# Three-branch sequence mixer block with merge, convolutional gated FFN, final norm

A Trainium2 kernel in Tile, and a series of changes to it. Each change is traced through the code, then its result is given.

The kernel first records its operations, apart from those that `load_consts` issues directly, in a `Plan`: each op lists the buffers it reads and writes, and `Plan.op` turns these into dependencies and into one first-write queue per buffer tag. `Plan.schedule` then simulates five engines, picks ready ops by priority, and gives a buffer a slot only when its tag has a free one and the buffer is next in its queue. `run` emits the ops in the order of their simulated starts, with one tile tag per slot. Large products run as seven block products per `Quad`, accumulated in PSUM banks x, y and z, with each operand split into a high and a low F32R part. Results go from stage to stage through DRAM buffers or as SBUF tiles: projections, three branches, gated sum, merge, FFN, and a last normalisation that is stored to `self.out`.

## The inputs

The reference program's inputs, by name, type and shape:

~~~text
x: float32 [1, 1024, 1024]
norm_mix: float32 [1, 1024]
w_in: float32 [1, 1024, 10768]
ssd_conv_w: float32 [1, 4, 1536]
ssd_conv_b: float32 [1, 1536]
ssd_dt_bias: float32 [1, 16]
ssd_a_log: float32 [1, 16]
ssd_d: float32 [1, 16]
ssd_norm: float32 [1, 1024]
lru_conv_w: float32 [1, 4, 1024]
lru_conv_b: float32 [1, 1024]
lru_w_a: float32 [1, 4, 256, 256]
lru_b_a: float32 [1, 1024]
lru_w_i: float32 [1, 4, 256, 256]
lru_b_i: float32 [1, 1024]
lru_lambda: float32 [1, 1024]
w_branch: float32 [1, 3, 1024, 1024]
w_o: float32 [1, 1024, 1024]
norm_ffn: float32 [1, 1024]
ffn_w_in: float32 [1, 1024, 6144]
ffn_conv_w: float32 [1, 3, 3072]
ffn_conv_b: float32 [1, 3072]
ffn_w_out: float32 [1, 3072, 1024]
norm_final: float32 [1024]
~~~

## The kernel

This version passes the check below. Parts that the changes do not touch are left out, as marked.

~~~python
import heapq
import numpy as np
import concourse.bass as bass
import concourse.tile as tile
from concourse import mybir
F32 = mybir.dt.float32
F32R = mybir.dt.float32r
AF = mybir.ActivationFunctionType
ALU = mybir.AluOpType
PSUM = bass.MemoryType.PSUM
DRAM = bass.MemoryType.DRAM
P = 128
T = 1024
D = 1024
KT = D // P
H = 512
NF = 24
EPS = 1e-6
W = H + 4
O = 4
SLOTS = {
    "E": 8,
# ... lines 23 to 30 left out
PSUMS = ("pd", "pc", "ch", "ps")
TABLES = {AF.Exp: ("exp",), AF.Sigmoid: ("sig",), AF.Tanh: ("exp", "sig"), AF.Silu: ("silu",),
          AF.Gelu_apprx_tanh: ("gelu",), AF.Sqrt: ("sqrt",), AF.Ln: ("ln",)}
class Buf:
    def __init__(self, name, tag, shape, dt):
        self.name, self.tag, self.shape, self.dt = name, tag, list(shape), dt
        self.t = None
        self.ops = 0
        self.writer = None
        self.readers = []
        self.slot = None
# ... lines 42 to 44 left out
class Plan:
    def __init__(self):
        self.ops = []
        self.queues = {}
    def buf(self, name, tag, shape=(P, W), dt=F32):
        return Buf(name, tag, shape, dt)
    def op(self, engs, fn, r=(), w=(), prio=0.0, table=None):
        o = Op()
        o.engs, o.fn, o.prio, o.table = engs, fn, prio, table
        o.lock = "DVE" in engs and len({id(b) for b in r if b.tag in PSUMS}) == 0
        o.idx = len(self.ops)
        o.deps, o.alloc, o.bufs = set(), [], []
        for b in r:
            assert b.writer is not None, b.name
            o.deps.add(b.writer)
        for b in w:
            if b.writer is None and b.tag is not None:
                o.alloc.append(b)
                self.queues.setdefault(b.tag, []).append(b)
            if b.writer is not None:
                o.deps.add(b.writer)
            o.deps.update(b.readers)
        for b in r:
            b.readers.append(o.idx)
        for b in w:
            b.writer = o.idx
            b.readers = []
        for b in {id(b): b for b in list(r) + list(w)}.values():
            b.ops += 1
            o.bufs.append(b)
        o.deps.discard(o.idx)
        self.ops.append(o)
        return o
    SWAP = 5.0
    LAG = {"PE": 0.2, "ACT": 0.16, "DVE": 0.14, "POOL": 0.1, "DMA": 0.0}
    def lag(self, a, engs):
        if a == "PE" and "PE" in engs:
            return 0.0
        return self.LAG[a] + (0.12 if "PE" in engs else 0.0)
    def schedule(self, slots):
        ops = self.ops
        for o in ops:
            o.left, o.succ, o.ready, o.eng = len(o.deps), [], 0.0, None
        for o in ops:
            for d in o.deps:
                ops[d].succ.append(o)
        free = {t: [(0.0, s) for s in range(n)] for t, n in slots.items()}
        head = {t: 0 for t in self.queues}
        engines = ("PE", "ACT", "DVE", "POOL", "DMA")
        ready = {e: [] for e in engines}
        busy = {e: 0.0 for e in engines}
        table = None
        port = 0.0
        events = [0.0]
        pend = []
        done = []
        live = {}
        def offer(o):
            for e in o.engs:
                heapq.heappush(ready[e], (o.prio, o.idx))
        for o in ops:
            if not o.left:
                offer(o)
        n_done = 0
        t = 0.0
        while events:
            t = heapq.heappop(events)
            while done and done[0][0] <= t:
                _, _, o = heapq.heappop(done)
                n_done += 1
                for b in o.bufs:
                    b.ops -= 1
                    if b.ops == 0 and b.tag is not None:
                        free[b.tag].append((o.end, b.slot))
                for s in o.succ:
                    s.left -= 1
                    s.ready = max(s.ready, o.end + self.lag(o.eng, s.engs))
                    if not s.left:
                        if s.ready <= t:
                            offer(s)
                        else:
                            heapq.heappush(pend, (s.ready, s.idx))
                            heapq.heappush(events, s.ready)
            while pend and pend[0][0] <= t:
                offer(ops[heapq.heappop(pend)[1]])
            for e in engines:
                if busy[e] > t:
                    continue
                skipped, pick = [], None
                while ready[e]:
                    item = heapq.heappop(ready[e])
                    o = ops[item[1]]
                    if o.eng is not None:
                        continue
                    need = {}
                    ok = not (port > t and (e == "POOL" or (e == "DVE" and o.lock)))
                    for b in o.alloc:
                        k = need.get(b.tag, 0)
                        q = self.queues[b.tag]
                        if len(free[b.tag]) <= k or q[head[b.tag] + k] is not b:
                            ok = False
                            break
                        need[b.tag] = k + 1
                    if not ok:
                        skipped.append(item)
                        continue
                    if pick is None:
                        pick = (item, o)
                        if e != "ACT" or o.table is None or table in o.table:
                            break
                        continue
                    if o.table is None or table in o.table:
                        if item[0] < pick[0][0] + 4.0:
                            skipped.append(pick[0])
                            pick = (item, o)
                            break
                    skipped.append(item)
                    if item[0] > pick[0][0] + 4.0:
                        break
                if e == "DVE" and pick and pick[1].lock and "POOL" in pick[1].engs and busy["POOL"] <= t:
                    keep = []
                    while ready[e] and ready[e][0][0] < pick[0][0] + self.SWAP:
                        item = heapq.heappop(ready[e])
                        o = ops[item[1]]
                        if o.eng is not None:
                            continue
                        keep.append(item)
                        if not o.lock and not o.alloc:
                            keep.pop()
                            keep.append(pick[0])
                            pick = (item, o)
                            break
                    skipped += keep
                for item in skipped:
                    heapq.heappush(ready[e], item)
                if pick is None:
                    continue
                o = pick[1]
                for b in o.alloc:
                    head[b.tag] += 1
                    fl = free[b.tag]
                    fl.sort()
                    b.slot = fl.pop(0)[1]
                dur = o.engs[e]
                if e == "ACT" and o.table is not None and table not in o.table:
                    dur += 1.3
                    table = o.table[0]
                o.eng, o.start, o.end = e, t, t + dur
                if e == "POOL" or (e == "DVE" and o.lock):
                    port = t + dur
                busy[e] = t + dur
                if e == "DMA":
# ... lines 197 to 199 left out
                heapq.heappush(events, busy[e])
        assert n_done == len(ops), [
            (o.idx, o.engs, [b.name for b in o.bufs]) for o in ops if o.eng is None][:5]
        return sorted(ops, key=lambda o: (o.start, o.idx))
def fap(ap, n):
    return ap
class K:
    def __init__(self, tc, ins, out):
        self.tc, self.nc, self.i, self.out = tc, tc.nc, ins, out
        self.pl = Plan()
        self.now = 0.0
        self.nconv = 0
    def act(self, out, in_, func=AF.Copy, r=(), w=(), n=H, prio=None, scale=None, bias=None):
        kw = {}
        dur = 0.093 + 0.000833 * n
        def fn(e):
            kw = {}
            if scale is not None:
                kw["scale"] = scale() if callable(scale) else scale
            if bias is not None:
                kw["bias"] = bias() if callable(bias) else bias
            e.activation(out(), in_(), func, **kw)
        dur += 0.093 * ((scale is not None and callable(scale)) + (bias is not None))
        return self.pl.op({"ACT": dur}, fn, r, w, self.now if prio is None else prio, TABLES.get(func))
    def vec(self, fn, r, w, n=H, prio=None, pool=False, fast=False, dur=None):
        d = dur if dur else 0.07 + (0.00055 if fast else 0.00105) * n
        engs = {"DVE": d}
        if pool and not any(b.tag in PSUMS for b in list(r) + list(w)):
            engs["POOL"] = 0.15 + 0.0021 * n
        return self.pl.op(engs, fn, r, w, self.now if prio is None else prio)
    def gps(self, fn, r, w, n=H, prio=None):
        return self.pl.op({"POOL": 0.15 + 0.0021 * n}, fn, r, w, self.now if prio is None else prio)
    def pe(self, fn, dur, r, w, prio=None):
        return self.pl.op({"PE": dur}, fn, r, w, self.now if prio is None else prio)
    def dma(self, out, in_, r, w, kb=256, prio=None):
        self.pl.op({"DMA": max(0.46, kb / 360.0)}, lambda e: e.dma_start(out(), in_()), r, w,
                   self.now if prio is None else prio)
    def E(self, name, tag="E"):
        return self.pl.buf(name, tag)
    def R(self, name, tag, n=H):
        return self.pl.buf(name, tag, (P, n), F32R)
    def PS(self, name, tag="pc"):
        return self.pl.buf(name, tag, (P, H))
    def dram(self, name):
        b = self.pl.buf(name, None)
        b.t = self.dpool.tile([P, H], F32, name=name)
        return b
    def store(self, d, src, prio=None):
        self.dma(lambda: d.t, lambda: src.t[:, O:], [src], [d], prio=prio)
    def load(self, name, tag, d, prio=None):
        b = self.E(name, tag)
        self.dma(lambda: b.t[:, O:], lambda: d.t, [d], [b], prio=prio)
        return b
    def load_in(self, name, tag, ap, prio=None):
        b = self.E(name, tag)
        n = 1
        for s in ap.shape[1:]:
            n *= s
        assert n <= H
        self.dma(lambda: b.t[:, O : O + n], lambda: ap, [], [b], kb=n / 2, prio=prio)
        return b
    OPS = ("B11", "B21", "T1", "T2", "T3", "T4", "B22")
    def build_set(self, raws, order, name, prio, step=2.5):
        res = {}
        raw = {}
        def get(p, half, t, pr, again=False):
            key = p + 4 * half, t
            if not callable(raws):
                return raws[key[0]][t]
            if again or key not in raw:
                raw[key] = raws(*key, pr)
            return raw[key]
        def split(key, p, b, pr):
            h = self.R(f"{name}{key}h{p}", f"{key}h{p}")
            l = self.R(f"{name}{key}l{p}", f"{key}l{p}")
            ap = lambda: b.t if b.tag in PSUMS else b.t[:, O:]
            self.act(lambda: h.t, ap, r=[b], w=[h], prio=pr)
            self.vec(lambda e: e.tensor_tensor(l.t, ap(), h.t.bitcast(F32), ALU.subtract),
                     [b, h], [l], pool=True, prio=pr)
            res[key, p] = (h, l)
        def sub(key, p, a, b, pr):
            ps = self.PS(f"{name}{key}_{p}")
            self.vec(lambda e: e.tensor_tensor(ps.t, a.t[:, O:], b.t[:, O:], ALU.subtract), [a, b], [ps], prio=pr)
            split(key, p, ps, pr)
            return ps
        for m, key in enumerate(self.OPS):
            for n, p in enumerate(order):
                pr = prio + step * m + 0.6 * n
                x = lambda half, t, again=False: get(p, half, t, pr - 7.0, again)
                if key == "T1":
                    t1 = sub(key, p, x(0, 1), x(0, 0), pr)
                    a, b = x(0, 0), x(1, 1)
                    self.vec(lambda e, a=a, b=b, t1=t1: e.tensor_tensor(
                        a.t[:, O:], b.t[:, O:], t1.t, ALU.subtract), [b, t1], [a], prio=pr)
                elif key == "T2":
                    split(key, p, x(0, 0), pr)
                elif key == "T3":
                    sub(key, p, x(1, 1), x(0, 1), pr)
                elif key == "T4":
                    sub(key, p, x(1, 0, True), x(0, 0), pr)
                else:
                    split(key, p, x(int(key[1]) - 1, int(key[2]) - 1), pr)
        return res
    QT = 84 * 0.2135
    PROD = {1: ("A11", "B11", "x"), 6: ("S2", "T2", "y"), 2: ("A12", "B21", "x"), 7: ("S3", "T3", "y"),
            5: ("S1", "T1", "z"), 4: ("A22", "T4", "y"), 3: ("S4", "B22", "z")}
    ALL = (1, 5, 6, 2, 7, 4, 3)
    class Quad:
        def __init__(q, k, src, bset, order, name, use, tag="E"):
            q.k, q.src, q.bset, q.order, q.name, q.use, q.tag = k, src, bset, order, name, use, tag
            q.raw, q.sums, q.A, q.ps, q.e, q.done = {}, {}, {}, {}, {}, set()
        def load(q, t, strips):
            for s in strips:
                b = q.k.pl.buf(f"wr{s}_{q.name}{len(q.done)}", "WR", (P, KT * P))
                q.k.dma(lambda b=b: b.t, lambda s=s: q.src[:, s * KT * P : (s + 1) * KT * P], [], [b], kb=512,
                        prio=t - 22.0 + 0.1 * s)
                q.raw[s] = b
            q.sums, q.A = {}, {}
        def block(q, key):
            b, h = q.raw[int(key[1]) - 1], int(key[2]) - 1
            return b, (lambda: b.t[:, h * H : (h + 1) * H])
        SUMS = {"S1": ("A21", "A22", ALU.add), "S2": ("S1", "A11", ALU.subtract),
                "S3": ("A11", "A21", ALU.subtract), "S4": ("A12", "S2", ALU.subtract)}
        def operand(q, key, t):
            if key[0] == "A":
                return q.block(key)
            if key not in q.sums:
                x, y, op = q.SUMS[key]
                (a, aap), (b, bap) = q.operand(x, t), q.operand(y, t)
                if key == "S3":
                    s = q.k.PS(f"{q.name}{key}_{len(q.done)}", "ps")
                elif key == "S1":
                    s = q.k.PS(f"{q.name}{key}_{len(q.done)}", "ch")
                else:
                    s = a if key == "S2" else b
                q.k.vec(lambda e: e.tensor_tensor(s.t, aap(), bap(), op), [a, b], [s], prio=t - 1.0)
                q.sums[key] = (s, lambda: s.t)
            return q.sums[key]
        def prep(q, prods, t, step):
            for n, j in enumerate(prods):
                key = q.k.PROD[j][0]
                pr = t + n * step - 14.0
                b, ap = q.operand(key, pr)
                h = q.k.R(f"{q.name}{key}h", "AH")
                l = q.k.R(f"{q.name}{key}l", "AL")
                q.k.act(lambda h=h: h.t, ap, r=[b], w=[h], prio=pr)
                q.k.vec(lambda e, l=l, ap=ap, h=h: e.tensor_tensor(l.t, ap(), h.t.bitcast(F32), ALU.subtract),
                        [b, h], [l], pool=True, prio=pr)
                q.A[j] = (h, l)
        def comb(q, out, a, bank, pr):
            ps = q.ps[bank]
            q.k.vec(lambda e: e.tensor_tensor(out.t[:, O:], a.t[:, O:], ps.t, ALU.add), [a, ps], [out], prio=pr)
        def run(q, prods, t, step):
            k = q.k
            for n, j in enumerate(prods):
                _, bop, bank = k.PROD[j]
                pr, end = t + n * step, t + (n + 1) * step
                start = bank not in q.ps
                if start:
                    q.ps[bank] = k.PS(f"{bank}_{q.name}", "pd")
                ps = q.ps[bank]
                ah, al = q.A[j]
                for m, p in enumerate(q.order):
                    bh, bl = q.bset[bop, p]
                    def fn(e, m=m, p=p, bh=bh, bl=bl, ah=ah, al=al, ps=ps, start=start):
                        c = slice(p * P, (p + 1) * P)
                        kw = dict(skip_group_check=True)
                        e.matmul(ps.t, ah.t[:, c], bh.t, start=(start and m == 0), stop=False, **kw)
                        e.matmul(ps.t, ah.t[:, c], bl.t, start=False, stop=False, **kw)
                        e.matmul(ps.t, al.t[:, c], bh.t, start=False, stop=(m == 3), **kw)
                    k.pe(fn, 3 * 0.2145, [ah, al, bh, bl], [ps], prio=pr + 0.01 * m)
                q.done.add(j)
# ... lines 372 to 381 left out
                elif j == 4:
                    q.comb(q.e[1], q.e[1], "y", end)
                    q.use(1, 0, q.e[1], sb(1), False)
                elif j == 3:
                    q.comb(q.e[2], q.e[2], "z", end)
                    q.use(0, 1, q.e[2], sb(2), False)
                if j in (5, 7) and {5, 7} <= q.done:
                    q.comb(q.e[3], q.e[3], "z", end)
                if j in (4, 5, 7) and {4, 5, 7} <= q.done:
                    q.use(1, 1, q.e[3], sb(3), False)
    def quads(self, specs, bset, order, paces, early=2, defer=False):
        qs = [self.Quad(self, w, bset, order, name, use, tag) for w, name, use, tag in specs]
        first, late = (1, 2), (5, 3) if defer else ()
        mid = [j for j in self.ALL if j not in first and j not in late]
        prog = [(q, first, (0,)) for q in qs[:early]]
        prog += [(q, mid, (0, 1)) for q in qs[:early]]
        prog += [(q, [j for j in self.ALL if j not in late], (0, 1)) for q in qs[early:]]
        prog += [(q, late, (0, 1)) for q in qs if late]
        t = self.now
        for q, prods, strips in prog:
            step = paces[qs.index(q)] / 7
            q.load(t, strips)
            q.prep(prods, t, step)
            q.run(prods, t, step)
            t += step * len(prods)
        self.now = t
    def out_buf(self, name, buf, ap, ps, func=AF.Copy, tag="E"):
        o = self.E(f"o_{name}", tag) if ps else buf
        if ps or func != AF.Copy:
            self.act(lambda: o.t[:, O:], ap, func, r=[buf], w=[o])
        return o
    def use_func(self, dst, func=AF.Copy):
        def use(s, half, buf, ap, ps):
            d = dst(s, half)
            self.store(d, self.out_buf(d.name, buf, ap, ps, func))
        return use
    def conv(self, raw, halo, w, b, taps, name):
        cv = self.E(f"cv_{name}")
        if halo is None:
            self.vec(lambda e: e.memset(raw.t[:, O - 3 : O], 0.0), [], [raw], n=3, pool=True)
        else:
            self.vec(lambda e: e.tensor_copy(raw.t[:, O - 3 : O], halo()), [self.halo], [raw], n=3)
        self.act(lambda: cv.t[:, O:], lambda: raw.t[:, O:], AF.Identity, r=[raw], w=[cv],
                 scale=lambda: w(taps - 1), bias=b)
        for s in range(1, taps):
            self.vec(lambda e, s=s: e.scalar_tensor_tensor(
# ... lines 428 to 432 left out
        def use(s, half, buf, ap, ps):
            ch = chan(s)
            d = dst(s, half)
            raw = self.out_buf(d.name, buf, ap, ps)
            h0 = nq % 4 * 8 + s * 4
            hs = slice(h0, h0 + 3)
            cv = self.conv(raw, (lambda: self.halo.t[:, hs]) if half else None,
                           lambda k: w(ch, k), lambda: b(ch), taps, d.name)
            if not half:
                self.vec(lambda e: e.tensor_copy(self.halo.t[:, hs], raw.t[:, W - 3 :]), [raw], [self.halo], n=3)
            if func is not None:
                self.act(lambda: cv.t[:, O:], lambda: cv.t[:, O:], func, r=[cv], w=[cv])
            self.store(d, cv)
        return use
    def rstd(self, acc, n, name):
        ps = self.PS(f"ss_{name}")
        self.pe(lambda e: e.matmul(ps.t, self.c["ones"], acc.t[:, O:], start=True, stop=True), 0.86,
                [acc], [ps])
        self.act(lambda: acc.t[:, O:], lambda: ps.t, AF.Ln, r=[ps], w=[acc], scale=1.0 / n,
                 bias=lambda: self.c["eps"])
        self.act(lambda: acc.t[:, O:], lambda: acc.t[:, O:], AF.Exp, r=[acc], w=[acc], scale=-0.5)
    def sum_sq(self, ps, sqs, first, last):
        def fn(e):
            for n, sq in enumerate(sqs):
                for s in range(4):
                    e.matmul(ps.t[:, s : s + 1], sq.t[:, O + s * P : O + (s + 1) * P], self.c["ones"][:, :1],
                             start=first and n == 0 and s == 0, stop=last and n == len(sqs) - 1, skip_group_check=True)
        self.pe(fn, 0.86 * len(sqs), sqs, [ps])
    def rstd_ps(self, ps, n, tmp):
        r = lambda: tmp.t[:, O : O + 4]
        self.act(r, lambda: ps.t[:, :4], AF.Sqrt, r=[ps], w=[tmp], n=4, scale=1.0 / n,
                 bias=lambda: self.c["eps"])
        self.vec(lambda e: e.reciprocal(r(), r()), [tmp], [tmp], dur=0.1)
        self.pe(lambda e: [e.matmul(ps.t[:, s * P : (s + 1) * P], tmp.t[:, O + s, None].to_broadcast([P, P]),
                                    self.c["ident"], start=True, stop=True) for s in range(4)], 0.87, [tmp], [ps])
        return ps
    def add_sq(self, acc, b, name, tag="L", tmp=None):
        if acc.writer is None:
            self.act(lambda: acc.t[:, O:], lambda: b.t[:, O:], AF.Square, r=[b], w=[acc])
        else:
            sq = tmp or self.E(f"sq_{name}", tag)
            self.act(lambda: sq.t[:, O:], lambda: b.t[:, O:], AF.Square, r=[b], w=[sq])
            self.vec(lambda e: e.tensor_tensor(acc.t[:, O:], acc.t[:, O:], sq.t[:, O:], ALU.add),
                     [acc, sq], [acc], pool=True)
    def scale_by(self, b, g, r):
        rap = lambda: r.t if r.tag == "pc" else r.t[:, O:]
        self.vec(lambda e: e.scalar_tensor_tensor(b.t[:, O:], b.t[:, O:], g(), rap(), ALU.mult, ALU.mult),
                 [b, r], [b])
    def softplus(self, out, w, x, tmp, n):
# ... lines 482 to 484 left out
        def absx(e_):
            e, s, s2 = tmp()
            v.scalar_tensor_tensor(e, x(), -1.0, x(), ALU.mult, ALU.max)
        def head(e_):
            e, s, s2 = tmp()
            v.tensor_scalar(s, e, 2.0, None, ALU.add)
            v.reciprocal(s, s)
            v.tensor_tensor(s, s, e, ALU.mult)
            v.tensor_tensor(s2, s, s, ALU.mult)
            v.tensor_scalar(e, s2, 1.0 / 19, None, ALU.mult)
        def steps(ds):
            def fn(e_):
                e, s, s2 = tmp()
                for d in ds:
                    v.scalar_tensor_tensor(e, e, 1.0 / d, s2, ALU.add, ALU.mult)
            return fn
        def tail(e_):
            e, s, s2 = tmp()
            v.scalar_tensor_tensor(e, e, 1.0, s, ALU.add, ALU.mult)
            v.tensor_scalar(s, x(), 0.0, None, ALU.max)
            v.scalar_tensor_tensor(out(), e, 2.0, s, ALU.mult, ALU.add)
# ... lines 506 to 511 left out
    CONSTS = [("ident", P), ("tri", P), ("norm_mix", 8), ("norm_ffn", 8), ("norm_final", 8),
# ... lines 513 to 515 left out
    def load_consts(self):
        nc, sm = self.nc, self.small
        n = sum(s for _, s in self.CONSTS)
        t = sm.tile([P, n], F32, name="consts")
# ... lines 520 to 524 left out
        ones = sm.tile([P, P], F32, name="ones")
        nc.vector.memset(ones, 1.0)
        eps = sm.tile([P, 1], F32, name="eps")
        nc.vector.memset(eps, EPS)
        self.c["ones"], self.c["eps"] = ones, eps
        self.dt, self.acs, self.sd, self.dec = (
            sm.tile([P, KT, 16], F32, name=n) for n in ("dt", "acs", "sd", "dec"))
        self.sel = sm.tile([P, 16], F32R, name="selr")
        nc.vector.tensor_copy(self.sel, self.c["sel"])
        self.cc = sm.tile([P, KT], F32, name="lru_c")
        self.lcar = sm.tile([P, KT], F32, name="lru_carry")
        self.halo = self.fixed("halo", sm.tile([P, 32], F32, name="halo"))
# ... lines 537 to 539 left out
    def fixed(self, name, t):
        b = self.pl.buf(name, None)
        b.t = t
        b.writer = self.pl.op({"DVE": 0.0}, lambda e: None, [], [], -1e9).idx
        return b
    def start(self):
# ... lines 546 to 580 left out
        def tr(e):
            for ch in range(8):
                s = slice(O + (ch % 4) * P, O + (ch % 4) * P + P)
                e.transpose(pt.t[:, ch * 16 : ch * 16 + 16], dtc[ch // 4].t[:16, s], c["ident"][:16, :16])
# ... lines 585 to 599 left out
        def sums(e):
            for j, m in enumerate((c["tri"], strict.t[:, O : O + P], c["ones"])):
                e.matmul(pc.t[:, j * P : (j + 1) * P], m, a_(), start=True, stop=True)
# ... lines 603 to 628 left out
        return bset
    def ssd(self, pd, zd, yd, p0, unit):
        c = self.c
        acc = [self.E(f"acc_ssd{t}", "K") for t in range(2)]
# ... lines 633 to 660 left out
        return acc
    def ssd_pair(self, j, t, g, cm, btm, cbt, car, pd, zd, yd, acc, now):
        c = self.c
        nm = f"{j}_{t}"
# ... lines 665 to 725 left out
        def diag(e):
            for s in range(4):
                for hh in range(2):
                    q = O + s * P + hh * 64
                    e.matmul(psy.t[hh * 64 : hh * 64 + 64, s * P : (s + 1) * P], xdt.t[:, q : q + 64],
                             at(m[hh], s), start=True, stop=True)
# ... lines 732 to 781 left out
            def fn(e, g=g, p_=p_):
                for k in range(2):
                    s = slice((2 * g + k) * P, (2 * g + k + 1) * P)
                    h, l = xr[k]
                    e.matmul(p_.t, wh.t[:, s], h.t, start=(k == 0), stop=False)
                    e.matmul(p_.t, wh.t[:, s], l.t, start=False, stop=False)
                    e.matmul(p_.t, wl.t[:, s], h.t, start=False, stop=(k == 1))
# ... lines 789 to 818 left out
    def ret(self, qd, kd, vd, sgd, yd, gl, p0, unit):
        n = 0
        for h in range(4):
            tbl = self.load_in(f"tbl{h}", "C", self.i["ret_tbl"][h])
            car = self.E(f"rcar{h}", "C")
            for t in range(2):
                self.now = p0 + n * unit
                n += 1
                self.ret_half(h, t, tbl, car, qd, kd, vd, sgd, yd, gl[h])
    def ret_half(self, h, t, tbl, car, qd, kd, vd, sgd, yd, gamma):
# ... lines 829 to 881 left out
        for e_ in range(2):
            py = self.PS(f"ps_ry{nm}{e_}")
            def fn(e, py=py, x=vt[e_], s_=st[e_], sc=sc, qx=qx, t=t):
                for s in range(4):
                    d = slice(s * P, (s + 1) * P)
                    first = t == 0 and s == 0
                    e.matmul(py.t[:, d], at(x, s), at(sc, s), start=True, stop=first)
                    if not first:
                        e.matmul(py.t[:, d], at(s_, s), at(qx, s), start=False, stop=True)
# ... lines 891 to 904 left out
    def record(self, gl):
# ... lines 906 to 916 left out
        def named(kind, base):
            def dst(s, half):
                return pd.setdefault((kind, base + s, half), self.dram(f"{kind}{base + s}_{half}"))
            return dst
# ... lines 921 to 925 left out
        def q(name, use, pace):
            specs.append((src(), name, use, "E"))
            paces.append(pace)
            tnow[0] += pace
# ... lines 930 to 932 left out
        q("C", self.use_conv(named("C", 0), lambda s: 10 + s, cw, cb, 4, AF.Silu), F1)
        for j in R4:
            q(f"xs{j}", self.use_conv(named("xs", 2 * j), lambda s, j=j: 2 * j + s, cw, cb, 4, AF.Silu), F1)
        tssd = tnow[0]
        for j in R4:
            q(f"lx{j}", self.use_conv(named("lx", 2 * j), lambda s, j=j: 2 * j + s, lw, lb, 4, None), F2)
        for h in R4:
            q(f"qk{h}", self.use_rot(pd, h), F2)
        for j in R4:
            q(f"v{j}", self.use_func(named("v", 2 * j)), F2)
        tret = tnow[0]
        for j in R4:
            q(f"g{j}", self.use_func(named("g", 2 * j), AF.Silu), F2)
        for j in R4:
            q(f"ly{j}", self.use_func(named("ly", 2 * j), AF.Gelu_apprx_tanh), F2)
        tlru = tnow[0]
        for b in range(3):
            for j in R4:
                q(f"gt{b}{j}", self.use_func(lambda s, half, b=b, j=j: pd.setdefault(
                    ("gt", b, j + 4 * s, half), self.dram(f"gt{b}_{j + 4 * s}_{half}")), AF.Sigmoid), F2)
        self.quads(specs, bset, order1, paces, early=self.EARLY)
        tend = self.now
        sub = lambda kind: {(j, t): pd[kind, j, t] for kk, j, t in [k for k in pd if k[0] == kind]}
        yd = [[[dr(f"yd{b}_{k}_{t}") for t in range(2)] for k in range(KT)] for b in range(3)]
        rs = self.ssd(pd, sub("z"), yd[0], tssd + 10, self.UNIT[0])
        self.ret(sub("q"), sub("k"), sub("v"), sub("g"), yd[2], gl, tret + 20, self.UNIT[1])
        self.lru(sub("lx"), sub("ly"), yd[1], tlru + 20, self.UNIT[2])
        self.now = tend
        md = None
        for nb, b in enumerate((0, 2, 1)):
            self.now = now = tend + nb * (4 * self.QT + 6)
            def raws(k, t, pr, b=b):
                x = self.load(f"yl{b}_{k}{t}", "C", yd[b][k][t], prio=pr)
                if b == 0:
                    self.now = pr + 3.0
                    self.scale_by(x, lambda: c["ssd_norm"][:, k : k + 1], rs[t])
                return x
            bset = self.build_set(raws, R4, f"y{b}", now - 12)
            self.now = now
            nd = {}
            specs = []
            res = [[None, None] for _ in range(KT)]
            for j in R4:
                def use(s, half, buf, ap, ps, j=j, nb=nb, b=b, md=md, nd=nd, res=res):
                    k = j + 4 * s
                    g = self.load(f"gl{b}_{k}{half}", "L" if nb < 2 or j < 2 else "L", pd["gt", b, k, half],
                                  prio=self.now - 8)
                    out = g if not ps and nb < 2 else buf
                    if ps:
                        out = self.E(f"m{b}_{k}{half}", self.rtag(j) if nb == 2 else "E")
                    else:
                        out = buf
                    self.vec(lambda e: e.tensor_tensor(out.t[:, o], ap(), g.t[:, o], ALU.mult),
                             [buf, g], [out], pool=not ps)
                    if nb:
                        m = self.load(f"ml{b}_{k}{half}", "L", md[k, half], prio=self.now - 8)
                        self.vec(lambda e: e.tensor_tensor(out.t[:, o], out.t[:, o], m.t[:, o], ALU.add),
                                 [out, m], [out], pool=True)
                    if nb < 2:
                        nd[k, half] = dr(f"md{nb}_{k}{half}")
                        self.store(nd[k, half], out)
                    else:
                        res[k][half] = out
                specs.append((i["w_branch"][b, j], f"br{b}{j}", use, self.rtag(j) if nb == 2 else "E"))
            self.quads(specs, bset, R4, [self.QT] * 4)
            md = nd
        now = self.now + 6
        bset = self.build_set(res, R4, "mg", now - 12)
        self.now = now
        acc = [self.E(f"acc_ffn{t}", "K") for t in range(2)]
        x2 = [[None, None] for _ in range(KT)]
        xd = {}
        specs = []
        for j in R4:
            def use(s, half, buf, ap, ps, j=j):
                k = j + 4 * s
                x = self.load_in(f"xx{k}{half}", "L", i["xT"][k][:, half * H : (half + 1) * H], prio=self.now - 8)
                out = self.E(f"x2_{k}{half}", self.rtag(j)) if ps else buf
                self.vec(lambda e: e.tensor_tensor(out.t[:, o], ap(), x.t[:, o], ALU.add), [buf, x], [out],
                         pool=not ps)
                xd[k, half] = dr(f"xd{k}{half}")
                self.store(xd[k, half], out)
                self.add_sq(acc[half], out, f"f{k}{half}", tmp=x)
                x2[k][half] = out
            specs.append((i["w_o"][j], f"wo{j}", use, self.rtag(j)))
        self.quads(specs, bset, R4, [self.QT] * 4, defer=True)
        for t in range(2):
            ps = self.PS(f"ss_ffn{t}")
            self.sum_sq(ps, [acc[t]], True, True)
            self.rstd_ps(ps, D, acc[t])
            for k in range(KT):
                self.scale_by(x2[k][t], lambda k=k: c["norm_ffn"][:, k : k + 1], ps)
        now = self.now + 10
        bset = self.build_set(x2, R4, "h2", now - 10)
        self.now = now
        fw = lambda ch, k: c["ffn_conv_w"][:, ch * 3 + k : ch * 3 + k + 1]
        fb = lambda ch: c["ffn_conv_b"][:, ch : ch + 1]
        gd = {}
        specs = []
        for f in range(NF):
            cvs = {}
            def use(s, half, buf, ap, ps, f=f, cvs=cvs):
                if s == 0:
                    raw = self.out_buf(f"fa{f}{half}", buf, ap, ps)
                    hs = slice(f % 4 * 8, f % 4 * 8 + 3)
                    cv = self.conv(raw, (lambda: self.halo.t[:, hs]) if half else None,
                                   lambda k: fw(f, k), lambda: fb(f), 3, f"fa{f}{half}")
                    if not half:
                        self.vec(lambda e: e.tensor_copy(self.halo.t[:, hs], raw.t[:, W - 3 :]), [raw],
                                 [self.halo], n=3)
                    self.act(lambda: cv.t[:, o], lambda: cv.t[:, o], AF.Gelu_apprx_tanh, r=[cv], w=[cv])
                    cvs[half] = (cv, cv)
                else:
                    cvs[half, 1] = buf
                if half in cvs and (half, 1) in cvs:
                    a, u = cvs[half][0], cvs[half, 1]
                    self.vec(lambda e: e.tensor_tensor(a.t[:, o], a.t[:, o], u.t[:, o], ALU.mult), [a, u], [a],
                             pool=True)
                    gd[f, half] = dr(f"g{f}{half}")
                    self.store(gd[f, half], a)
            specs.append((i["ffn_in"][f], f"ff{f}", use, "E"))
        self.quads(specs, bset, R4, [self.QT] * NF)
        acc = [self.E(f"acc_fin{t}", "K") for t in range(2)]
        x3 = [[None, None] for _ in range(KT)]
        for ch in range(3):
            now = self.now + (4 if ch else 0)
            def raws(k, t, pr, ch=ch):
                return self.load(f"gl{ch}_{k}{t}", "C", gd[8 * ch + k, t], prio=pr)
            bset = self.build_set(raws, R4, f"g{ch}", now - 12)
            self.now = now
            nd = {}
            specs = []
            for j in R4:
                def use(s, half, buf, ap, ps, j=j, ch=ch, xd=xd, nd=nd):
                    k = j + 4 * s
                    x = self.load(f"xl{ch}_{k}{half}", "L", xd[k, half], prio=self.now - 8)
                    out = self.E(f"x3_{ch}{k}{half}", self.rtag(j) if ch == 2 else "E") if ps else buf
                    self.vec(lambda e: e.tensor_tensor(out.t[:, o], ap(), x.t[:, o], ALU.add), [buf, x], [out],
                             pool=not ps)
                    if ch < 2:
                        nd[k, half] = dr(f"xe{ch}{k}{half}")
                        self.store(nd[k, half], out)
                    else:
                        self.add_sq(acc[half], out, f"e{k}{half}", tmp=x)
                        x3[k][half] = out
                specs.append((i["ffn_out"][ch, j], f"fo{ch}{j}", use, self.rtag(j) if ch == 2 else "E"))
            self.quads(specs, bset, R4, [self.QT] * 4, defer=ch == 2)
            xd = nd
        for t in range(2):
            ps = self.PS(f"ss_fin{t}")
            self.sum_sq(ps, [acc[t]], True, True)
            self.rstd_ps(ps, D, acc[t])
            for k in range(KT):
                b = x3[k][t]
                self.scale_by(b, lambda k=k: c["norm_final"][:, k : k + 1], ps)
                d = self.pl.buf(f"out{k}{t}", None)
                d.t = self.out[k][:, t * H : (t + 1) * H]
                self.store(d, b)
    @staticmethod
    def rtag(j):
        return "C" if j < 2 else "E"
    EARLY = 4
    TDT = 60.0
    PACE = (18.0, 25.0)
    UNIT = (14.0, 18.0, 22.0)
    def use_rot(self, pd, h):
        tabs = {}
        o = slice(O, W)
        def use(s, half, buf, ap, ps):
            if half not in tabs:
                hc = slice(half * H, (half + 1) * H)
                tabs[half] = [self.load_in(f"{n}{h}{half}", "E", self.i[n][:, hc], prio=self.now - 10)
                              for n in ("cos", "sin")]
            cos, sin = tabs[half]
            b = self.out_buf(f"rot{h}{s}{half}", buf, ap, ps)
            t = self.E(f"rt{h}{s}{half}")
            for a, z in ((0, 64), (64, 0)):
                self.vec(lambda e, a=a, z=z: e.tensor_tensor(
                    t.t[a : a + 64, o], b.t[z : z + 64, o], sin.t[z : z + 64, o], ALU.mult), [b, sin], [t])
            self.vec(lambda e: e.tensor_tensor(b.t[:, o], b.t[:, o], cos.t[:, o], ALU.mult), [b, cos], [b],
                     pool=True)
            self.vec(lambda e: e.tensor_tensor(b.t[:, o], b.t[:, o], t.t[:, o], ALU.add), [b, t], [b], pool=True)
            d = pd["qk"[s], h, half] = self.dram(f"rot{'qk'[s]}{h}{half}")
            self.store(d, b)
        return use
    def run(self, gl):
        tc, nc = self.tc, self.nc
        with tc.tile_pool(name="small", bufs=1) as small, \
                tc.tile_pool(name="big", bufs=1) as pool, \
                tc.tile_pool(name="psum", bufs=1, space=PSUM) as psum, \
                tc.tile_pool(name="dram", bufs=1, space=DRAM) as dpool:
# ... lines 1124 to 1133 left out
            with tc.manual_schedule():
                for op in ops:
                    for b in op.alloc:
                        pl = psum if b.tag in PSUMS else pool
                        b.t = pl.tile(b.shape, b.dt, name=b.name, tag=f"{b.tag}_{b.slot}")
                    op.fn(eng[op.eng])
def pairs():
    z0, xbc, dt, ly, lx, q, k, vv, rg, gt = np.cumsum([0, 1024, 1536, 16, 1024, 1024, 512, 512, 1024, 1024])
    st = lambda base, n: np.arange(base + n * P, base + (n + 1) * P)
    eo = lambda a: np.concatenate([a[0::2], a[1::2]])
    two = lambda base: [(st(base, 2 * j), st(base, 2 * j + 1)) for j in range(4)]
    res = two(z0) + [(st(xbc, 8), st(xbc, 9)), (st(xbc, 10), st(xbc, 11))] + two(xbc) + two(lx)
    res += [(eo(st(q, h)), eo(st(k, h))) for h in range(4)]
    res += two(vv) + two(rg) + two(ly)
    for b in range(3):
        res += [(st(gt, 8 * b + j), st(gt, 8 * b + j + 4)) for j in range(4)]
    return res, dt
# ... lines 1151 to 1153 left out
    def strips(w, cols):
        kt = w.shape[0] // P
        a = np.stack([np.stack([w[:, s].reshape(kt, P, P) for s in pr]) for pr in cols])
        return np.ascontiguousarray(a.transpose(0, 3, 1, 2, 4)).reshape(len(cols), P, 2 * kt * P)
# ... lines 1158 to 1209 left out
def kernel(**inputs):
# ... lines 1211 to 1215 left out
    ins = {
        k[3:-5]: nc.dram_tensor(k, a.shape, mybir.dt.from_np(a.dtype), kind="ExternalInput").ap()
        for k, a in arrays.items()
    }
    out = nc.dram_tensor("out_0_dram", (KT, P, T), F32, kind="ExternalOutput").ap()
# ... lines 1221 to 1226 left out
~~~

## The check

Each version is built for the chip and then run in the instruction-level simulator with its race detector on. The run must end, and the outputs must be finite and agree with the reference within bounds. A version can fail by a data race (a PSUM bank conflict among them), a semaphore race, a deadlock, NaN or inf, wrong values, a read of memory that it has not written, or a refusal by the build. The simulator fills memory that was never written with NaN and refuses most reads of bytes that still belong to an earlier tile. Tile gives a tile its slot at its first write; tiles of one tag take their slots in the order in which the code first writes them, while other ready work may be reordered; a deadlock over slots is found when the kernel is built.

## Change 1, to the kernel above

This one passes the check and is taken as given; a later change starts from it.

~~~diff
--- before.py
+++ after.py
@@ -105,6 +105,15 @@
         for o in ops:
             if not o.left:
                 offer(o)
+        def fits(o):
+            need = {}
+            for b in o.alloc:
+                n = need.get(b.tag, 0)
+                q = self.queues[b.tag]
+                if len(free[b.tag]) <= n or q[head[b.tag] + n] is not b:
+                    return False
+                need[b.tag] = n + 1
+            return True
         n_done = 0
         t = 0.0
         while events:
@@ -136,15 +145,7 @@
                     o = ops[item[1]]
                     if o.eng is not None:
                         continue
-                    need = {}
-                    ok = not (port > t and (e == "POOL" or (e == "DVE" and o.lock)))
-                    for b in o.alloc:
-                        k = need.get(b.tag, 0)
-                        q = self.queues[b.tag]
-                        if len(free[b.tag]) <= k or q[head[b.tag] + k] is not b:
-                            ok = False
-                            break
-                        need[b.tag] = k + 1
+                    ok = not (port > t and (e == "POOL" or (e == "DVE" and o.lock))) and fits(o)
                     if not ok:
                         skipped.append(item)
                         continue
~~~

## Change 2, on top of change 1

~~~diff
--- before.py
+++ after.py
@@ -75,7 +75,7 @@
         o.deps.discard(o.idx)
         self.ops.append(o)
         return o
-    SWAP = 5.0
+    SWAP, WIN = 20.0, 8.0
     LAG = {"PE": 0.2, "ACT": 0.16, "DVE": 0.14, "POOL": 0.1, "DMA": 0.0}
     def lag(self, a, engs):
         if a == "PE" and "PE" in engs:
@@ -155,12 +155,12 @@
                             break
                         continue
                     if o.table is None or table in o.table:
-                        if item[0] < pick[0][0] + 4.0:
+                        if item[0] < pick[0][0] + self.WIN:
                             skipped.append(pick[0])
                             pick = (item, o)
                             break
                     skipped.append(item)
-                    if item[0] > pick[0][0] + 4.0:
+                    if item[0] > pick[0][0] + self.WIN:
                         break
                 if e == "DVE" and pick and pick[1].lock and "POOL" in pick[1].engs and busy["POOL"] <= t:
                     keep = []
@@ -170,7 +170,7 @@
                         if o.eng is not None:
                             continue
                         keep.append(item)
-                        if not o.lock and not o.alloc:
+                        if not o.lock and fits(o):
                             keep.pop()
                             keep.append(pick[0])
                             pick = (item, o)
@@ -260,7 +260,7 @@
         self.dma(lambda: b.t[:, O : O + n], lambda: ap, [], [b], kb=n / 2, prio=prio)
         return b
     OPS = ("B11", "B21", "T1", "T2", "T3", "T4", "B22")
-    def build_set(self, raws, order, name, prio, step=2.5):
+    def build_set(self, raws, order, name, prio):
         res = {}
         raw = {}
         def get(p, half, t, pr, again=False):
@@ -285,8 +285,8 @@
             return ps
         for m, key in enumerate(self.OPS):
             for n, p in enumerate(order):
-                pr = prio + step * m + 0.6 * n
-                x = lambda half, t, again=False: get(p, half, t, pr - 7.0, again)
+                pr = prio + self.STEP * m + 0.6 * n
+                x = lambda half, t, again=False: get(p, half, t, pr - self.RAW, again)
                 if key == "T1":
                     t1 = sub(key, p, x(0, 1), x(0, 0), pr)
                     a, b = x(0, 0), x(1, 1)
@@ -313,7 +313,7 @@
             for s in strips:
                 b = q.k.pl.buf(f"wr{s}_{q.name}{len(q.done)}", "WR", (P, KT * P))
                 q.k.dma(lambda b=b: b.t, lambda s=s: q.src[:, s * KT * P : (s + 1) * KT * P], [], [b], kb=512,
-                        prio=t - 22.0 + 0.1 * s)
+                        prio=t - q.k.STRIP + 0.1 * s)
                 q.raw[s] = b
             q.sums, q.A = {}, {}
         def block(q, key):
@@ -339,7 +339,7 @@
         def prep(q, prods, t, step):
             for n, j in enumerate(prods):
                 key = q.k.PROD[j][0]
-                pr = t + n * step - 14.0
+                pr = t + n * step - q.k.PREP
                 b, ap = q.operand(key, pr)
                 h = q.k.R(f"{q.name}{key}h", "AH")
                 l = q.k.R(f"{q.name}{key}l", "AL")
@@ -390,7 +390,8 @@
                     q.comb(q.e[3], q.e[3], "z", end)
                 if j in (4, 5, 7) and {4, 5, 7} <= q.done:
                     q.use(1, 1, q.e[3], sb(3), False)
-    def quads(self, specs, bset, order, paces, early=2, defer=False):
+    def quads(self, specs, bset, order, paces, early=None, defer=False):
+        early = self.FIRST if early is None else early
         qs = [self.Quad(self, w, bset, order, name, use, tag) for w, name, use, tag in specs]
         first, late = (1, 2), (5, 3) if defer else ()
         mid = [j for j in self.ALL if j not in first and j not in late]
@@ -961,14 +962,14 @@
         self.now = tend
         md = None
         for nb, b in enumerate((0, 2, 1)):
-            self.now = now = tend + nb * (4 * self.QT + 6)
+            self.now = now = tend + nb * (4 * self.QT + self.GAP)
             def raws(k, t, pr, b=b):
                 x = self.load(f"yl{b}_{k}{t}", "C", yd[b][k][t], prio=pr)
                 if b == 0:
-                    self.now = pr + 3.0
-                    self.scale_by(x, lambda: c["ssd_norm"][:, k : k + 1], rs[t])
+                    self.act(lambda: x.t[:, o], lambda: x.t[:, o], r=[x], w=[x], prio=pr + 3.0,
+                             scale=lambda: c["ssd_norm"][:, k : k + 1])
                 return x
-            bset = self.build_set(raws, R4, f"y{b}", now - 12)
+            bset = self.build_set(raws, R4, f"y{b}", now - self.LEAD)
             self.now = now
             nd = {}
             specs = []
@@ -978,7 +979,9 @@
                     k = j + 4 * s
                     g = self.load(f"gl{b}_{k}{half}", "L" if nb < 2 or j < 2 else "L", pd["gt", b, k, half],
                                   prio=self.now - 8)
-                    out = g if not ps and nb < 2 else buf
+                    if b == 0:
+                        self.vec(lambda e: e.tensor_tensor(g.t[:, o], g.t[:, o], rs[half].t[:, o], ALU.mult),
+                                 [g, rs[half]], [g], pool=True)
                     if ps:
                         out = self.E(f"m{b}_{k}{half}", self.rtag(j) if nb == 2 else "E")
                     else:
@@ -997,8 +1000,8 @@
                 specs.append((i["w_branch"][b, j], f"br{b}{j}", use, self.rtag(j) if nb == 2 else "E"))
             self.quads(specs, bset, R4, [self.QT] * 4)
             md = nd
-        now = self.now + 6
-        bset = self.build_set(res, R4, "mg", now - 12)
+        now = self.now + self.GAP
+        bset = self.build_set(res, R4, "mg", now - self.LEAD)
         self.now = now
         acc = [self.E(f"acc_ffn{t}", "K") for t in range(2)]
         x2 = [[None, None] for _ in range(KT)]
@@ -1059,7 +1062,7 @@
             now = self.now + (4 if ch else 0)
             def raws(k, t, pr, ch=ch):
                 return self.load(f"gl{ch}_{k}{t}", "C", gd[8 * ch + k, t], prio=pr)
-            bset = self.build_set(raws, R4, f"g{ch}", now - 12)
+            bset = self.build_set(raws, R4, f"g{ch}", now - self.LEAD)
             self.now = now
             nd = {}
             specs = []
@@ -1092,10 +1095,11 @@
     @staticmethod
     def rtag(j):
         return "C" if j < 2 else "E"
-    EARLY = 4
+    PREP, LEAD, STEP, RAW, STRIP = 14.0, 10.0, 6.5, 9.0, 22.0
+    FIRST, EARLY, GAP = 3, 5, -3.0
     TDT = 60.0
-    PACE = (18.0, 25.0)
-    UNIT = (14.0, 18.0, 22.0)
+    PACE = (21.0, 25.0)
+    UNIT = (16.0, 21.0, 25.0)
     def use_rot(self, pd, h):
         tabs = {}
         o = slice(O, W)
~~~

The change retunes priority constants and early counts, lets the DVE swap pick allocating ops, and moves the rs factor from branch 0's inputs to its gate g. Two things are to be checked: whether Plan.schedule places every op under SLOTS with EARLY = 5 and FIRST = 3, and whether multiplying g by rs[half] gives each branch 0 output its token's factor exactly once.

`prog` records products (1, 2) for all early quads before any quad's others. WR, AH and AL are fetched anew for the second pass, and banks y and z do not open before it. Product 1 crosses, since `e[1]` becomes an output by adding y (6, 7, 4): one "E" buffer per quad. Five of them plus one quad's `e[2]` and `e[3]` make 7 of 8. In the FFN `cvs` also keeps `cv`, so three quads hold 6 and the peak is 8; `f % 4` keeps their halo columns apart. Priorities, `SWAP` and `WIN` only rank ops. A swapped-in op has passed `fits(o)` before any slot is taken, and the displaced pick returns through `keep`.

`raws` scales each fresh load, T4's reload included, by `ssd_norm` alone. The Trainium skill's page "TensorE: Matmul & The Clock Gate" defines a matmul as `lhsT.T @ rhs`, so a factor on a token column of rhs passes to that output column. `rstd` leaves one value per token on all partitions. `use` multiplies `g` by `rs[half]` once, and the product with `ap()` depends on that write of `g`. Each output gets its factor once.

Verdict: it passes the check.

Result: the version passed the check.

## Change 3, on top of change 2

~~~diff
--- before.py
+++ after.py
@@ -979,9 +979,7 @@
                     k = j + 4 * s
                     g = self.load(f"gl{b}_{k}{half}", "L" if nb < 2 or j < 2 else "L", pd["gt", b, k, half],
                                   prio=self.now - 8)
-                    if b == 0:
-                        self.vec(lambda e: e.tensor_tensor(g.t[:, o], g.t[:, o], rs[half].t[:, o], ALU.mult),
-                                 [g, rs[half]], [g], pool=True)
+                    out = g if not ps and nb < 2 else buf
                     if ps:
                         out = self.E(f"m{b}_{k}{half}", self.rtag(j) if nb == 2 else "E")
                     else:
@@ -1000,8 +998,8 @@
                 specs.append((i["w_branch"][b, j], f"br{b}{j}", use, self.rtag(j) if nb == 2 else "E"))
             self.quads(specs, bset, R4, [self.QT] * 4)
             md = nd
-        now = self.now + self.GAP
-        bset = self.build_set(res, R4, "mg", now - self.LEAD)
+        now = self.now + 6
+        bset = self.build_set(res, R4, "mg", now - 12)
         self.now = now
         acc = [self.E(f"acc_ffn{t}", "K") for t in range(2)]
         x2 = [[None, None] for _ in range(KT)]
~~~

The multiplication of g by rs[half] is replaced with an assignment to out, and the merge stage uses 6 and 12 for GAP and LEAD. Two things are to be checked: whether Plan.schedule places every op under SLOTS with the new merge priorities, and whether branch 0's product carries both ssd_norm and the rs factor of its token half exactly once.

`now` for the merge becomes `self.now + 6`, and `build_set` receives `now - 12`. Both reach the ops as `prio`, which ranks ready ops; whether an op fits is decided by `fits(o)` from `free` and `head`. The buffers and their order in each tag's queue stay those of the version it starts from, and the two "K" tiles of `rs` have fewer ops and are released sooner. Placement holds.

In the version it starts from, `raws` applies one factor for `b == 0`: the `self.act` with `scale=lambda: c["ssd_norm"][:, k : k + 1]`, a value per channel. The factor per token came from the removed op, `g` times `rs[half]`. The line put in its place binds `out`, and the `if ps` and `else` below it rebind `out` at once, so it computes nothing.

After the change no op in the branch loop reads `rs`. Branch 0 multiplies its gate with the product of unnormalised tokens, and `md` carries that into the sums with branches 2 and 1. The missing factor differs by token and stands on one of three summands, so the later norms cannot cancel it. The output is wrong.

Verdict: it gives wrong values.

Result: the version gave wrong values.

~~~text
output 0 (1, 1024, 1024): relative error 3.708e-01 (under 2e-2 is asked for); farthest at (0, 1, 444): 4.978234767913818 for -23.793102264404297
~~~

## Change 4, to the kernel above

~~~diff
--- before.py
+++ after.py
@@ -1058,7 +1058,7 @@
             now = self.now + (4 if ch else 0)
             def raws(k, t, pr, ch=ch):
                 return self.load(f"gl{ch}_{k}{t}", "C", gd[8 * ch + k, t], prio=pr)
-            bset = self.build_set(raws, R4, f"g{ch}", now - 12)
+            bset = self.build_set(raws, R4, f"g{ch}", now - self.LEAD)
             self.now = now
             nd = {}
             specs = []
@@ -1091,10 +1091,11 @@
     @staticmethod
     def rtag(j):
         return "C" if j < 2 else "E"
-    EARLY = 4
+    PREP, LEAD, STEP, RAW, STRIP = 14.0, 10.0, 6.5, 9.0, 22.0
+    FIRST, EARLY, GAP = 3, 5, -3.0
     TDT = 60.0
-    PACE = (18.0, 25.0)
-    UNIT = (14.0, 18.0, 22.0)
+    PACE = (21.0, 25.0)
+    UNIT = (16.0, 21.0, 25.0)
     def use_rot(self, pd, h):
         tabs = {}
         o = slice(O, W)
~~~

The ffn_out build_set takes its lead from self.LEAD, EARLY goes from 4 to 5, PACE and UNIT grow, and further class constants are added. Two things are to be checked: whether the buffers that five early quads hold open fit SLOTS so that Plan.schedule places every op, and whether each reused b.slot is rewritten only after its former tile's last access.

`prog` records products (1, 2) for all of `qs[:5]` and then, quad by quad, their other five. `q.load` and `q.prep` run again for the second pass, so no WR, AH or AL buffer crosses. `PROD` puts 1 and 2 in bank x and the rest in y and z, so no open accumulation crosses either. Product 1 does: `e[1]` becomes an output by adding y, the sum of 6, 7 and 4. That is one "E" buffer per quad, five in all, and `e[2]` and `e[3]` of the quad at work need products 6 and 7, which makes 7 of 8. `LEAD` and, as far as the printed lines show, `PACE` and `UNIT` reach only priorities, which rank ops that fit. No printed line reads the other new constants.

`b.ops` counts every op that names `b`. A slot returns to `free` only in the `done` loop, when `b.ops` is 0 and the last op's end is at or before `t`; a new owner starts at `t` or later. `run` emits ops by start, with tile tag `f"{b.tag}_{b.slot}"` in pools of `bufs=1`, so the former tile's accesses all precede the rewrite and Tile orders the two.

Verdict: it passes the check.

Result: the version passed the check.
